# A change to a kernel

A Trainium2 kernel in Tile for eight cores. Each change is traced through the code before it is run; then its result is given, and at the end why.

## The inputs

From the reference program:

~~~python
D_MODEL = 2048
BATCH = 1
SEQ = 512
DEPTH = 1
GRID_W = 64
MIX_WIDTH = D_MODEL
MLA_HEADS = 8
MLA_NOPE = 128
MLA_ROPE = 64
MLA_V = 128
MLA_Q_RANK = 512
MLA_KV_RANK = 256
ROPE_THETA = 10000.0
NA_HEADS = 8
NA_HEAD_DIM = 128
NA_ROWS_MAX = 8
NA_COLS = 16
D_FF = 4 * D_MODEL
Q_BLOCK = 128
NORM_EPS = 1e-6
MLA_WIDTH = MLA_HEADS * MLA_V
NA_WIDTH = NA_HEADS * NA_HEAD_DIM
MLA_QK = MLA_NOPE + MLA_ROPE
IN_COLS = MLA_Q_RANK + MLA_KV_RANK + MLA_ROPE + 3 * NA_WIDTH
kernel_name = "hybrid_mla_natten_sqrelu_block"
_drawn_inputs = setup_float32
def setup_float32(seed: int = 0) -> dict:
    key = jax.random.key(0)
    ks = jax.random.split(key, 20)
    f32 = jnp.float32
    def nrm(k, shape, scale):
        return jax.random.normal(k, shape, f32) * scale
    def gain(k, n):
        return 1.0 + 0.02 * jax.random.normal(k, (DEPTH, n), f32)
    return {
        "x": jax.random.normal(ks[0], (BATCH, SEQ, D_MODEL), f32),
        "attn_norm_g": gain(ks[1], D_MODEL),
        "w_in": nrm(ks[2], (DEPTH, D_MODEL, IN_COLS), D_MODEL ** -0.5),
        "q_norm_g": gain(ks[3], MLA_Q_RANK),
        "w_uq": nrm(ks[4], (DEPTH, MLA_Q_RANK, MLA_HEADS * MLA_QK), MLA_Q_RANK ** -0.5),
        "kv_norm_g": gain(ks[5], MLA_KV_RANK),
        "w_ukv": nrm(ks[6], (DEPTH, MLA_KV_RANK, MLA_HEADS * (MLA_NOPE + MLA_V)), MLA_KV_RANK ** -0.5),
        "na_rpb": nrm(ks[7], (DEPTH, NA_HEADS, 2 * NA_ROWS_MAX - 1, 2 * NA_COLS - 1), 0.5),
        "mla_out_norm_g": gain(ks[8], MLA_WIDTH),
        "na_out_norm_g": gain(ks[9], NA_WIDTH),
        "w_out": nrm(ks[10], (DEPTH, MIX_WIDTH, D_MODEL), MIX_WIDTH ** -0.5),
        "mlp_norm_g": gain(ks[11], D_MODEL),
        "w_ff1": nrm(ks[12], (DEPTH, D_MODEL, D_FF), D_MODEL ** -0.5),
        "w_ff2": nrm(ks[13], (DEPTH, D_FF, D_MODEL), (1.5 * D_FF) ** -0.5),
        "final_norm_g": 1.0 + 0.02 * jax.random.normal(ks[14], (D_MODEL,), f32),
    }
def setup_float32(seed=0):
    import zlib
    import numpy as np
    out = dict(_drawn_inputs(seed))
    spreads = {}
    factors = {'q_norm_g': 5.861,
     'kv_norm_g': 3.314,
     'mla_out_norm_g': 5.713,
     'na_out_norm_g': 5.424,
     'mlp_norm_g': 4.31,
     'final_norm_g': 2.8}
    for name, (base, spread) in spreads.items():
        noise = np.random.default_rng([zlib.crc32(name.encode()), seed]).standard_normal(out[name].shape)
        drawn = base * np.exp(spread * noise) if base else spread * noise
        out[name] = __import__('jax').numpy.asarray(drawn.astype(out[name].dtype))
    for name, factor in factors.items():
        out[name] = (out[name] * factor).astype(out[name].dtype)
    return out
def setup_inputs():
    return {k: jnp.asarray(v).astype(jnp.bfloat16) for k, v in setup_float32(0).items()}
~~~

## The kernel

This version passes the check below.

~~~python
import numpy as np
import ml_dtypes
import concourse.bass as bass
from concourse import mybir
BF = mybir.dt.bfloat16
F32 = mybir.dt.float32
ACT = mybir.ActivationFunctionType
ALU = mybir.AluOpType
AX = mybir.AxisListType
ALL = ("core_a", "core_b", "hbm")
EPS = 1e-6
NEG = -1e30
def input_shard_spec():
    return {
        "w_uq": (None, None, ALL),
        "w_ukv": (None, None, ALL),
        "na_rpb": (None, ALL, None, None),
        "mla_out_norm_g": (None, ALL),
        "mlp_norm_g": (None, ALL),
        "na_out_norm_g": (None, ALL),
        "w_out": (None, None, ALL),
        "w_ff1": (None, None, ALL),
        "w_ff2": (None, ALL, None),
    }
def _constants():
    bf = ml_dtypes.bfloat16
    p = np.arange(128)
    ident = np.eye(128)
    flip = ((p[:, None] // 64 == p[None, :] // 64) & (p[:, None] % 64 + p[None, :] % 64 == 63)) * 1.0
    half = 32
    inv = 10000.0 ** (-np.arange(half, dtype=np.float64) / half)
    ang = inv[:, None] * np.arange(512)[None, :]
    cos64 = np.concatenate([np.cos(ang)] * 2, 0)
    sin64 = np.concatenate([np.sin(ang)] * 2, 0)
    cs = np.concatenate([cos64, sin64], 0)
    cos2 = np.concatenate([cos64, cos64], 0)
    sin2 = np.concatenate([sin64, sin64], 0)
    dup = np.zeros((128, 128))
    rot = np.zeros((128, 128))
    for m in range(128):
        k = m % 64
        dup[k, m] = 1.0
        if k < 32:
            rot[32 + k, m] = -1.0
        else:
            rot[k - 32, m] = 1.0
    c = p % 64
    start = np.clip(c - 8, 0, 48)
    cp = np.arange(64)
    inw = (cp[None, :] >= start[:, None]) & (cp[None, :] < start[:, None] + 16)
    mneg = np.where(inw, 0.0, NEG)
    sel = np.zeros((128, 64))
    for q in range(128):
        sel[q, q % 16] = 1.0
        sel[q, 48 + q % 16] = 1.0
    grp = (p[:, None] % 16 == p[None, :] % 16) * 1.0
    s2 = np.stack([p < 4, (p >= 4) & (p < 6)], 1) * 1.0
    skv = np.repeat(s2[:, 1:2], 128, 1)
    bfpack = np.concatenate([dup, rot, s2, skv, cos2, sin2, cs, flip, mneg, sel, grp], 1).astype(bf)
    return ident.astype(bf), bfpack
PACK = (("dup", 128), ("rot", 128), ("s2", 2), ("skv", 128), ("cos2", 512), ("sin2", 512), ("cs", 512),
        ("flip", 128), ("mneg", 64), ("sel", 64), ("grp", 128))
PACK0 = 386
PACKC = 1410
PACK1 = 1922
def kernel(tc, ins, outs):
    nc = tc.nc
    G = [list(range(8))]
    out = outs[0]
    ident_np, pack_np = _constants()
    ident_d = nc.inline_tensor(ident_np, name="ident_c")
    pack_d = nc.inline_tensor(pack_np, name="pack_c")
    NPK = pack_np.shape[1]
    pid = nc.sync.partition_id()
    pid_v = nc.vector.partition_id()
    pid_a = nc.scalar.partition_id()
    rpb_d = nc.dram_tensor("rpb_pad", [1, 576], BF)
    x3 = ins["x"][0].rearrange("(t p) d -> p t d", p=128)
    w_in = ins["w_in"][0]
    from contextlib import ExitStack
    def after(dma, other):
        tc.add_manual_dep(
            dma.ins, other.ins.name, mybir.DependencyInfo(mybir.DependencyClass.Sync, mybir.DependencyReason.DATA), reason="turn"
        )
    with ExitStack() as es:
        per = es.enter_context(tc.sbuf_pool(name="per", bufs=1))
        work = es.enter_context(tc.sbuf_pool(name="work", bufs=2))
        psA = es.enter_context(tc.psum_pool(name="psA", bufs=1))
        psS = es.enter_context(tc.psum_pool(name="psS", bufs=3))
        psT = es.enter_context(tc.psum_pool(name="psT", bufs=1))
        es.enter_context(tc.manual_schedule())
        arena = es.enter_context(tc.sbuf_pool(name="arena", bufs=1))
        def at(kb, shape, dt, name):
            return arena.tile(shape, dt, name=name, tag=name, offset=int(kb * 1024))
        nc.scalar.add_instruction(
            mybir.InstLoadActFuncSet(act_func_set_id=6, name=nc.get_next_instruction_name(), engine=mybir.EngineType.Activation)
        )
        tpp = psT.tile([128, 2, 512], BF, name="tpp")
        turns = [0]
        def turn():
            turns[0] ^= 1
            return tpp[:, turns[0], :]
        ident = per.tile([128, 128], BF, name="ident")
        pack = per.tile([128, NPK], BF, name="pack")
        off = 0
        pk = {}
        for n, wd in PACK:
            pk[n] = pack[:, off : off + wd]
            off += wd
        warm = at(40, [128, 512], BF, "warm")
        nc.vector.memset(warm[:], 0.0)
        ones = per.tile([128, 128], BF, name="ones")
        nc.vector.memset(ones[:], 1.0)
        eps = per.tile([128, 1], F32, name="eps")
        nc.vector.memset(eps[:], EPS)
        gT = per.tile([128, 32], F32, name="gT")
        gcol = per.tile([128, 1], F32, name="gcol")
        nc.vector.memset(gT[:], 1.0)
        nc.vector.tensor_copy(gcol[:], gT[:, bass.ds(pid_v + 16, 1)])
        m8 = per.tile([128, 8], F32, name="m8")
        last = per.tile([128, 1], F32, name="last")
        nc.vector.memset(m8[:], 0.0)
        nc.vector.memset(m8[:, 7:8], 1.0)
        nc.vector.tensor_copy(last[:], m8[:, bass.ds(pid_v, 1)])
        zero = per.tile([128, 1], F32, name="zero")
        nc.vector.memset(zero[:], 0.0)
        w1 = per.tile([128, 16, 1024], BF, name="w1")
        wo = at(72, [128, 16, 256], BF, "wo")
        lat_all = at(48, [128, 8, 512], BF, "lat_all")
        n_all = [at(56 + 4 * h, [128, 8, 256], BF, f"n_all{h}") for h in range(2)]
        a_all = [at(64 + 4 * h, [128, 8, 256], BF, f"a_all{h}") for h in range(2)]
        lss_all = per.tile([8, 512], BF, name="lss_all")
        nss_all = [per.tile([8, 256], BF, name=f"nss_all{h}") for h in range(2)]
        ass_all = per.tile([8, 512], BF, name="ass_all")
        x2T = [[per.tile([128, 8, 256], BF, name=f"x2T{h}{m}") for m in range(2)] for h in range(2)]
        x2r = [per.tile([128, 512], BF, name=f"x2r{h}") for h in range(2)]
        xss_all = per.tile([128, 8, 4], F32, name="xss_all")
        graw = per.tile([16, 128], BF, name="graw")
        graw2 = per.tile([32, 128], BF, name="graw2")
        g_fin = per.tile([128, 256], BF, name="g_fin")
        wuq = per.tile([128, 4, 256], BF, name="wuq")
        wukv = per.tile([128, 2, 256], BF, name="wukv")
        T2 = per.tile([128, 14, 64], BF, name="T2")
        T2r = per.tile([128, 468], BF, name="T2r")
        rp = per.tile([1, 576], BF, name="rp")
        xTo = per.tile([128, 2, 512], F32, name="xTo")
        xown = per.tile([128, 4, 256], BF, name="xown")
        ss = per.tile([128, 4, 4], F32, name="ss")
        rx = per.tile([128, 4], F32, name="rx")
        rb = per.tile([128, 512], F32, name="rb")
        def inv_rms(dst, src, n, bias=None):
            nc.scalar.activation(dst, src, ACT.Ln, bias=eps[:] if bias is None else bias, scale=1.0 / n)
            nc.scalar.activation(dst, dst, ACT.Exp, scale=-0.5)
        xn = at(0, [128, 4, 2048], BF, "xn")
        xT = at(16, [128, 16, 512], BF, "xT")
        wl = at(32, [128, 16, 128], BF, "wl")
        wqkv = [at(36 + 4 * j, [128, 16, 128], BF, f"wn{j}") for j in range(3)]
        nc.gpsimd.dma_start(out=graw[:], in_=ins["attn_norm_g"][0].rearrange("(k p) -> k p", p=128))
        nc.sync.dma_start(out=ident[:], in_=ident_d[:, :])
        nc.gpsimd.memset(graw2[:], 1.0)
        for name, lo, hi in (("q_norm_g", 16, 20), ("kv_norm_g", 20, 22), ("mla_out_norm_g", 24, 25), ("na_out_norm_g", 25, 26), ("mlp_norm_g", 26, 28)):
            nc.gpsimd.dma_start(out=graw2[lo:hi, :], in_=ins[name][0].rearrange("(k p) -> k p", p=128))
        c1 = tc.collective(
            replica_groups=G,
            shared_outs=[t[:] for t in (lat_all, lss_all, *n_all, *a_all, *nss_all, ass_all, *x2T[0], *x2T[1], *x2r, xss_all)],
            sems=17,
        )
        cc = c1.__enter__()
        slots = iter(cc.sems)
        nc.gpsimd.memset(rp[:], 0.0)
        nc.gpsimd.dma_start(out=rp[:, 48 : 48 + 465], in_=ins["na_rpb"][0, 0].rearrange("a b -> (a b)").rearrange("(o f) -> o f", o=1))
        nc.gpsimd.dma_start(out=rpb_d[:, :], in_=rp[:])
        def load_in(dst, col, lo, hi, eng=nc.sync, core=None):
            return eng.dma_start(
                out=dst[:, lo:hi, :],
                in_=w_in[lo * 128 : hi * 128, bass.ds((pid if core is None else core) * 128 + col, 128)].rearrange("(k p) e -> p k e", p=128),
            )
        load_in(wl, 0, 0, 4, nc.scalar, pid_a)
        for c in range(8):
            nc.sync.dma_start(out=xn[:, :, c * 256 : (c + 1) * 256], in_=x3[:, :, c * 256 : (c + 1) * 256])
            if c in (3, 5):
                load_in(wl, 0, 2 * c - 2, 2 * c + 2)
        load_in(wl, 0, 12, 14)
        load_in(wl, 0, 14, 16)
        uq3 = ins["w_uq"][0].rearrange("(k p) e -> p k e", p=128)
        load_in(wqkv[0], 832, 0, 8)
        nc.sync.dma_start(out=wuq[:, :, 0:192], in_=uq3)
        nc.sync.dma_start(out=pack[:, 0:PACK0], in_=pack_d[:, 0:PACK0])
        load_in(wqkv[0], 832, 8, 12)
        wps = psS.tile([128, 512], F32, name="wps", tag="S")
        for i in range(6):
            nc.tensor.matmul(wps[:], warm[:, 0:128], warm[:], start=True, stop=True)
        gps = turn()[:, 0:16]
        nc.tensor.transpose(gps, graw[:], ident[0:16, 0:16])
        nc.vector.tensor_copy(gT[:, 0:16], gps)
        zacc = psA.tile([128, 512], F32, name="zacc", tag="A0")
        def latent(k):
            nc.tensor.matmul(zacc[:], wl[:, k, :], xT[:, k, :], start=k == 0, stop=k == 15)
        def square_x(c, t):
            junk = work.tile([128, 512], BF, name="junk")
            nc.scalar.activation(junk[:], xn[:, t, c * 512 : (c + 1) * 512], ACT.Square, accum_out=ss[:, t, c : c + 1])
        for k in range(16):
            if k < 12:
                square_x(k // 4, k % 4)
            elif k >= 14:
                square_x(3, k - 14)
            tp = psS.tile([128, 512], BF, name="xtp", tag="S")
            for t in range(4):
                nc.tensor.transpose(tp[:, t * 128 : (t + 1) * 128], xn[:, t, k * 128 : (k + 1) * 128], ident[:])
            nc.vector.tensor_scalar(xT[:, k, :], tp[:], gT[:, k : k + 1], None, ALU.mult)
            if 2 <= k < 14:
                latent(k - 2)
            if k == 9:
                gps2 = turn()[:, 0:32]
                nc.tensor.transpose(gps2, graw2[:], ident[0:32, 0:32])
                nc.vector.tensor_copy(gT[:, 16:32], gps2[:, 16:32])
                nc.vector.tensor_copy(gcol[:], gT[:, bass.ds(pid_v + 16, 1)])
        for k in range(12, 16):
            latent(k)
        def bcast(dst, src, pat="R p f -> S p R f", rearrange=None):
            sem = next(slots)
            if rearrange is None:
                inc = cc.remote_dma_broadcast_einops(dst[:], src, remote_sem=sem, repeat=pat)
            else:
                inc = cc.remote_dma_broadcast_einops(dst[:], src, remote_sem=sem, rearrange=rearrange)
            trig = cc.last_trigger
            cc.wait_inc(sem, inc, acquire=[dst[:]])
            return trig
        zl = per.tile([128, 512], BF, name="zl")
        ms = per.tile([128, 4], F32, name="ms")
        zl_done = nc.vector.tensor_scalar(zl[:], zacc[:], gcol[:], None, ALU.mult)
        lat_sent = bcast(lat_all, zl[:])
        square_x(3, 2)
        square_x(3, 3)
        nc.vector.tensor_reduce(ms[:], ss[:], AX.X, ALU.add)
        zsq = per.tile([128, 512], BF, name="zsq")
        nc.scalar.activation(zsq[:], zacc[:], ACT.Square)
        zrp = psS.tile([128, 512], F32, name="zrp", tag="S")
        zrow = per.tile([1, 512], BF, name="zrow")
        def latent_row():
            nc.tensor.matmul(zrp[0:1, :], ones[:, 0:1], zsq[:], start=True, stop=True)
            d = nc.vector.tensor_copy(zrow[:], zrp[0:1, :])
            bcast(lss_all, zrow[:], "R p f -> S (R p) f")
            return d
        qT = per.tile([128, 512], BF, name="qT")
        kT = per.tile([128, 512], BF, name="kT")
        nv = per.tile([128, 4, 128], BF, name="nv")
        qacc = psA.tile([128, 512], F32, name="qacc", tag="A1")
        def proj(acc, j, lo, hi):
            for k in range(lo, hi):
                nc.tensor.matmul(acc[:], wqkv[j][:, k, :], xT[:, k, :], start=k == 0, stop=k == 15)
        proj(qacc, 0, 0, 6)
        inv_rms(rx[:], ms[:], 2048)
        zrow_done = latent_row()
        seq = []
        def load(out_, in_, gate=None, depth=2):
            d = nc.sync.dma_start(out=out_, in_=in_)
            if gate is not None:
                after(d, gate)
            if len(seq) >= depth:
                after(d, seq[-depth])
            seq.append(d)
            return d
        after(nc.sync.dma_start(out=wukv[:], in_=ins["w_ukv"][0].rearrange("(k p) e -> p k e", p=128)), zrow_done)
        nc.sync.dma_start(out=pack[:, PACK0:PACKC], in_=pack_d[:, PACK0:PACKC])
        load_in(wqkv[0], 832, 12, 16)
        nc.sync.dma_start(out=pack[:, PACKC:PACK1], in_=pack_d[:, PACKC:PACK1])
        for i in range(2):
            load_in(wqkv[1], 832 + 1024, 8 * i, 8 * i + 8)
        nc.sync.dma_start(out=pack[:, PACK1:NPK], in_=pack_d[:, PACK1:NPK])
        for r2_ in range(2):
            base = rpb_d[:, :]
            src = bass.AP(tensor=base.tensor, offset=(1 - r2_) * 31, ap=[[1, 64], [1, 468]])
            nc.sync.dma_start(out=T2r[r2_ * 64 : (r2_ + 1) * 64], in_=src)
        for i in range(2):
            load_in(wqkv[2], 832 + 2048, 8 * i, 8 * i + 8)
        nc.sync.dma_start(out=xown[:], in_=x3[:, :, bass.ds(pid * 256, 256)])
        wo3 = ins["w_out"][0].rearrange("(k p) e -> p k e", p=128)
        for i in range(2):
            load(wo[:, 8 * i : 8 * i + 8, :], wo3[:, 8 * i : 8 * i + 8, :])
        load(g_fin[:], bass.AP(tensor=ins["final_norm_g"], offset=0, ap=[[256, 8], [0, 16], [1, 256]]))
        g_dir = per.tile([128, 128], BF, name="g_dir")
        load(g_dir[:], bass.AP(tensor=ins["final_norm_g"], offset=1920, ap=[[0, 128], [1, 128]]))
        def load_w1(b, gate=None):
            for i in range(2):
                load(
                    w1[:, 8 * i : 8 * i + 8, b * 256 : (b + 1) * 256],
                    ins["w_ff1"][0, i * 1024 : (i + 1) * 1024, b * 256 : (b + 1) * 256].rearrange("(k p) e -> p k e", p=128),
                    gate,
                )
        exq = per.tile([128, 4], F32, name="exq")
        nc.vector.tensor_scalar(exq[:], ms[:], EPS / 2048, EPS * EPS, ALU.mult, ALU.add)
        exb = per.tile([128, 4], BF, name="exb")
        nc.vector.tensor_scalar(exb[:], exq[:], 256.0, None, ALU.mult)
        rxh = per.tile([128, 2, 4], BF, name="rxh")
        nc.vector.tensor_copy(rxh[:, 0, :], rx[:])
        nc.vector.tensor_tensor(rxh[:, 1, :], rx[:], rxh[:, 0, :], ALU.subtract)
        def spread(col):
            return col.broadcast_to([128, 128])
        proj(qacc, 0, 6, 11)
        rps = psS.tile([128, 512], F32, name="rps", tag="S")
        for t in range(4):
            for j in range(2):
                nc.tensor.matmul(rps[:, t * 128 : (t + 1) * 128], spread(rxh[:, j, t : t + 1]), ident[:], start=t == 0 and j == 0, stop=t == 3 and j == 1, skip_group_check=True)
        nc.scalar.copy(rb[:], rps[:])
        kvb = psA.tile([128, 512], F32, name="kvb", tag="A0")
        for t in range(4):
            nc.tensor.matmul(kvb[:, t * 128 : (t + 1) * 128], spread(exb[:, t : t + 1]), ident[:], start=t == 0, stop=False, skip_group_check=True)
        proj(qacc, 0, 11, 12)
        def own_x(m):
            tp = psS.tile([128, 512], BF, name="xtp", tag="S")
            for t in range(4):
                nc.tensor.transpose(tp[:, t * 128 : (t + 1) * 128], xown[:, t, m * 128 : (m + 1) * 128], ident[:])
            nc.vector.tensor_copy(xTo[:, m, :], tp[:])
        nc.vector.tensor_scalar(wuq[:, :, 192:224], wuq[:, :, 160:192], -1.0, None, ALU.mult)
        nc.vector.tensor_copy(wuq[:, :, 224:256], wuq[:, :, 128:160])
        qn = at(8, [128, 512], BF, "qn")
        qr = at(9, [128, 512], BF, "qr")
        kn = at(10, [128, 512], BF, "kn")
        mv = at(11, [128, 4, 128], BF, "mv")
        krope = at(12, [128, 512], BF, "krope")
        k1 = at(32, [128, 512], F32, "k1")
        k2 = at(34, [128, 512], F32, "k2")
        kx = psS.tile([128, 512], F32, name="kx", tag="S")
        nc.tensor.matmul(kx[:], pk["dup"][0:64, :], lat_all[0:64, 6, :], start=True, stop=True)
        kr = psS.tile([128, 512], F32, name="kr", tag="S")
        nc.tensor.matmul(kr[:], pk["rot"][0:64, :], lat_all[0:64, 6, :], start=True, stop=True)
        nc.vector.tensor_tensor(k1[:], kx[:], pk["cos2"], ALU.mult)
        nc.vector.tensor_tensor(k2[:], kr[:], pk["sin2"], ALU.mult)
        nc.vector.tensor_tensor(k1[:], k1[:], k2[:], ALU.add)
        nc.tensor.matmul(kvb[:], pk["skv"][0:8, :], lss_all[:], start=False, stop=True, skip_group_check=True)
        rkvb = at(0, [128, 512], F32, "rkvb")
        inv_rms(rkvb[:], kvb[:], 256, bias=zero[:])
        qps = psA.tile([128, 512], F32, name="qps", tag="A2")
        for k in range(4):
            nc.tensor.matmul(qps[:], wuq[:, k, 0:128], lat_all[:, k, :], start=k == 0, stop=k == 3)
        nc.scalar.copy(qn[:], qps[:])
        kps = psA.tile([128, 512], F32, name="kps", tag="A3")
        for k in range(2):
            nc.tensor.matmul(kps[:], wukv[:, k, 0:128], lat_all[:, 4 + k, :], start=k == 0, stop=k == 1)
        nc.vector.tensor_tensor(kn[:], kps[:], rkvb[:], ALU.mult)
        nc.vector.tensor_tensor(krope[:], k1[:], rb[:], ALU.mult)
        stp = psS.tile([128, 8], F32, name="stp", tag="S")
        for t in range(4):
            nc.tensor.matmul(stp[:, 2 * t : 2 * t + 2], lss_all[:, t * 128 : (t + 1) * 128], pk["s2"][0:8, :], start=True, stop=True)
        rq = per.tile([128, 2, 4], F32, name="rq")
        st3 = stp[:].rearrange("p (t j) -> p j t", j=2)
        nc.vector.scalar_tensor_tensor(rq[:, 0, :], st3[:, 0, :], 1.0 / 512, exq[:], ALU.mult, ALU.add)
        nc.vector.scalar_tensor_tensor(rq[:, 1, :], st3[:, 1, :], 1.0 / 256, exq[:], ALU.mult, ALU.add)
        inv_rms(rq[:], rq[:], 1, bias=zero[:])
        q2ps = psS.tile([128, 512], F32, name="q2ps", tag="S")
        for k in range(4):
            nc.tensor.matmul(q2ps[:], wuq[:, k, 128:256], lat_all[:, k, :], start=k == 0, stop=k == 3)
        nc.vector.tensor_tensor(qr[:], q2ps[:], pk["cs"], ALU.mult)
        nc.vector.tensor_scalar(rq[:, 0, :], rq[:, 0, :], 192 ** -0.5, None, ALU.mult)
        vps = psA.tile([128, 512], F32, name="vps", tag="A2")
        for t in range(4):
            for k in range(2):
                nc.tensor.matmul(vps[:, t * 128 : (t + 1) * 128], lat_all[:, 4 + k, t * 128 : (t + 1) * 128], wukv[:, k, 128:256], start=k == 0, stop=k == 1)
        for t in range(4):
            nc.scalar.activation(mv[:, t, :], vps[:, t * 128 : (t + 1) * 128], ACT.Copy, scale=rq[:, 1, t : t + 1])
        PTm = at(0, [128, 4, 512], BF, "PTm")
        PTn = at(4, [128, 4, 512], BF, "PTn")
        Pt = {}
        def softmax(sps, key, scale):
            nm = work.tile([128, 1], F32, name="nm", bufs=4)
            nc.vector.tensor_reduce(nm[:], sps[:], AX.X, ALU.max, negate=True)
            P = work.tile([128, 512], BF, name="P", bufs=3)
            sm = work.tile([128, 1], F32, name="sm", bufs=4)
            nc.vector.tensor_tensor(nm[:], nm[:], scale, ALU.mult)
            nc.scalar.activation(P[:], sps[:], ACT.Exp, bias=nm[:], scale=scale, accum_out=sm[:])
            Pt[key] = (P, sm)
        def S_m(i):
            sps = psS.tile([128, 512], F32, name="sps", tag="S")
            nc.tensor.matmul(sps[:], qn[:, i * 128 : (i + 1) * 128], kn[:], start=True, stop=False)
            nc.tensor.matmul(sps[:], qr[:, i * 128 : (i + 1) * 128], krope[:], start=False, stop=True)
            softmax(sps, ("m", i), scale=rq[:, 0, i : i + 1])
        def S_n(i):
            sps = psS.tile([128, 512], F32, name="sps", tag="S")
            nc.tensor.matmul(sps[:], qT[:, i * 128 : (i + 1) * 128], kT[:], start=True, stop=True)
            nm = work.tile([128, 1], F32, name="nm", bufs=4)
            neg = at(34 - 2 * (i % 2), [128, 512], F32, f"neg{i}")
            nc.vector.tensor_tensor_reduce(
                neg[:], sps[:], T2[:, 6 - 2 * i : 14 - 2 * i, :].rearrange("p a b -> p (a b)"), -1.0, 1e38, ALU.add, ALU.min, nm[:]
            )
            P = work.tile([128, 512], BF, name="P", bufs=3)
            sm = work.tile([128, 1], F32, name="sm", bufs=4)
            nc.scalar.activation(P[:], neg[:], ACT.Exp, bias=nm[:], scale=-1.0, accum_out=sm[:])
            Pt["n", i] = (P, sm)
        def B(kind, i):
            P, sm = Pt[kind, i]
            rs = work.tile([128, 1], F32, name="rs")
            nc.vector.reciprocal(rs[:], sm[:])
            nc.vector.tensor_scalar(P[:], P[:], rs[:], None, ALU.mult)
        def Tr(kind, i):
            P, sm = Pt.pop((kind, i))
            PT = PTm if kind == "m" else PTn
            tp = turn()
            for k in range(4):
                nc.tensor.transpose(tp[:, k * 128 : (k + 1) * 128], P[:, k * 128 : (k + 1) * 128], ident[:])
            nc.scalar.copy(PT[:, :, i * 128 : (i + 1) * 128], tp.rearrange("p (k q) -> p k q", k=4))
        sqs = {}
        msq = per.tile([128, 512], BF, name="msq")
        def PV(kind, h, tag):
            v, PT, g, dst = (mv, PTm, gT[:, 24:25], a_all[h]) if kind == "m" else (nv, PTn, gT[:, 25:26], n_all[h])
            ops = psA.tile([128, 256], F32, name=f"{kind}ps", tag=tag)
            for k in range(4):
                nc.tensor.matmul(ops[:], v[:, k, :], PT[:, k, h * 256 : h * 256 + 256], start=k == 0, stop=k == 3)
            oT = per.tile([128, 256], BF, name=f"{kind}T{h}")
            nc.vector.tensor_scalar(oT[:], ops[:], g, None, ALU.mult)
            if kind == "m":
                sq = msq[:, h * 256 : (h + 1) * 256]
            else:
                sq = per.tile([128, 256], BF, name=f"nsq{h}")[:]
            nc.scalar.activation(sq, ops[:], ACT.Square)
            sqs[kind, h] = sq
            return bcast(dst, oT[:])
        def Row(sq, dst, n, name):
            sps = psS.tile([128, n], F32, name="sps", tag="S")
            nc.tensor.matmul(sps[0:1, :], ones[:, 0:1], sq, start=True, stop=True)
            row = per.tile([1, n], BF, name=name)
            nc.vector.tensor_copy(row[:], sps[0:1, :])
            bcast(dst, row[:], "R p f -> S (R p) f")
        def vproj(lo, hi):
            for k in range(lo, hi):
                for t in range(4):
                    nc.tensor.matmul(vacc[:, t * 128 : (t + 1) * 128], xT[:, k, t * 128 : (t + 1) * 128], wqkv[2][:, k, :], start=(k == 0 and t == 0), stop=(k == 15 and t == 3), skip_group_check=True)
        def row_rms(rows, name, n=256):
            bps = psS.tile([128, n], F32, name="sps", tag="S")
            nc.tensor.matmul(bps[:], ones[0:8, :], rows[:], start=True, stop=True)
            r = per.tile([128, n], F32, name=name)
            inv_rms(r[:], bps[:], 1024)
            return r
        def wide(r):
            return r.unsqueeze(1).broadcast_to([128, 2, 256])
        def out_am(psa, h, m):
            for k in range(8):
                nc.tensor.matmul(psa[:, m, :], wo[:, k, m * 128 : (m + 1) * 128], a_all[h][:, k, :], start=k == 0, stop=k == 7)
        def base_x(h, psa, rab):
            t1 = work.tile([128, 2, 256], F32, name="t1")
            nc.vector.tensor_tensor(t1[:], psa[:], wide(rab), ALU.mult)
            b_ = at(40 + 2 * h, [128, 2, 256], F32, f"bx{h}")
            nc.vector.tensor_tensor(b_[:], t1[:], xTo[:, :, h * 256 : (h + 1) * 256], ALU.add)
            return b_
        def out_n(h, tags, rnb):
            x2f = at(44 + 2 * h, [128, 2, 256], F32, f"x2f{h}")
            x2g = per.tile([128, 2, 256], BF, name=f"x2g{h}")
            for m in range(2):
                ps = psA.tile([128, 256], F32, name="psn", tag=tags[m])
                for k in range(8):
                    nc.tensor.matmul(ps[:], wo[:, 8 + k, m * 128 : (m + 1) * 128], n_all[h][:, k, :], start=k == 0, stop=k == 7)
                t2 = work.tile([128, 256], F32, name="t2")
                nc.vector.tensor_tensor(t2[:], ps[:], rnb[:], ALU.mult)
                nc.vector.tensor_tensor(x2f[:, m, :], t2[:], bx[h][:, m, :], ALU.add)
                nc.scalar.activation(x2g[:, m, :], x2f[:, m, :], ACT.Copy, scale=gT[:, 26 + m : 27 + m])
                sent = bcast(x2T[h][m], x2g[:, m, :])
            return x2f, sent
        x2d = per.tile([128, 128], BF, name="x2d")
        x2qs = []
        x2bs = []
        def own_x2(h, x2f):
            x2b = per.tile([128, 2, 256], BF, name=f"x2b{h}")
            x2q = per.tile([128, 2, 256], BF, name=f"x2q{h}")
            nc.vector.tensor_copy(x2b[:], x2f[:])
            nc.scalar.activation(x2q[:], x2f[:], ACT.Square)
            x2qs.append(x2q)
            x2bs.append(x2b)
        def send_x2(h):
            tp = psS.tile([128, 512], BF, name="xtp", tag="S")
            for t in range(2):
                for m in range(2):
                    nc.tensor.transpose(tp[:, t * 256 + m * 128 : t * 256 + m * 128 + 128], x2bs[h][:, m, t * 128 : (t + 1) * 128], ident[:])
            x2n = per.tile([128, 512], BF, name=f"x2n{h}")
            nc.vector.tensor_copy(x2n[:], tp[:])
            if h == 1:
                nc.vector.tensor_scalar(x2d[:], x2n[:, 384:512], last[:], None, ALU.mult)
            bcast(x2r[h], x2n[:], rearrange="R (S p) f -> S (R p) f")
        bx = [None] * 2
        proj(qacc, 0, 12, 16)
        S_m(0)
        kacc = psA.tile([128, 512], F32, name="kacc", tag="A0")
        proj(kacc, 1, 0, 1)
        S_m(1)
        proj(kacc, 1, 1, 2)
        S_m(2)
        proj(kacc, 1, 2, 8)
        B("m", 0)
        Tr("m", 0)
        nc.vector.scalar_tensor_tensor(qT[:], qacc[:], 128 ** -0.5, rb[:], ALU.mult, ALU.mult)
        proj(kacc, 1, 8, 11)
        B("m", 1)
        Tr("m", 1)
        B("m", 2)
        S_m(3)
        proj(kacc, 1, 11, 12)
        Tr("m", 2)
        tfp = psS.tile([128, 468], F32, name="tfp", tag="S")
        nc.tensor.matmul(tfp[:], pk["flip"], T2r[:], start=True, stop=True)
        T2f = at(32, [128, 468], BF, "T2f")
        nc.scalar.copy(T2f[:], tfp[:])
        win = T2f[:]
        win = bass.AP(tensor=win.tensor, offset=win.offset, ap=[win.ap[0], [31, 14], [1, 64]])
        nc.gpsimd.tensor_tensor(T2[:], win, pk["mneg"].unsqueeze(1).broadcast_to([128, 14, 64]), ALU.add)
        PV("m", 0, "A1")
        proj(kacc, 1, 12, 16)
        B("m", 3)
        nc.vector.tensor_tensor(kT[:], kacc[:], rb[:], ALU.mult)
        vacc = psA.tile([128, 512], F32, name="vacc", tag="A2")
        vproj(0, 1)
        Tr("m", 3)
        vproj(1, 4)
        S_n(0)
        S_n(1)
        PV("m", 1, "A3")
        vproj(4, 6)
        B("n", 0)
        S_n(2)
        B("n", 1)
        vproj(6, 12)
        Tr("n", 0)
        S_n(3)
        vproj(12, 13)
        Row(msq[:], ass_all, 512, "mrow")
        load_w1(0)
        B("n", 2)
        own_x(0)
        Tr("n", 1)
        vproj(13, 15)
        B("n", 3)
        own_x(1)
        Tr("n", 2)
        vproj(15, 16)
        nc.vector.tensor_tensor(
            nv[:], vacc[:].rearrange("p (t e) -> p t e", t=4), rx[:].unsqueeze(2).broadcast_to([128, 4, 128]), ALU.mult
        )
        psa0 = psA.tile([128, 2, 256], F32, name="psa", tag="A1")
        out_am(psa0, 0, 0)
        Tr("n", 3)
        PV("n", 0, "A0")
        rab = row_rms(ass_all, "rab", 512)
        out_am(psa0, 0, 1)
        Row(sqs["n", 0], nss_all[0], 256, "nrow0")
        PV("n", 1, "A3")
        psa1 = psA.tile([128, 2, 256], F32, name="psa", tag="A2")
        out_am(psa1, 1, 0)
        bx[0] = base_x(0, psa0, rab[:, 0:256])
        Row(sqs["n", 1], nss_all[1], 256, "nrow1")
        load_w1(1)
        rnb0 = row_rms(nss_all[0], "rnb0")
        x2f0, x2_sent0 = out_n(0, ("A0", "A3"), rnb0)
        out_am(psa1, 1, 1)
        bx[1] = base_x(1, psa1, rab[:, 256:512])
        rnb1 = row_rms(nss_all[1], "rnb1")
        x2f1, x2_sent1 = out_n(1, ("A1", "A2"), rnb1)
        load_w1(2, x2_sent0)
        load_w1(3, x2_sent1)
        own_x2(0, x2f0)
        own_x2(1, x2f1)
        w2 = at(0, [128, 8, 2048], BF, "w2")
        w23 = ins["w_ff2"][0].rearrange("(k p) e -> p k e", p=128)
        for c in range(4):
            for i in range(2):
                load(w2[:, 4 * i : 4 * i + 4, c * 512 : (c + 1) * 512], w23[:, 4 * i : 4 * i + 4, c * 512 : (c + 1) * 512])
        hT = at(32, [128, 8, 512], BF, "hT")
        recv = [at(48 + 4 * t, [128, 8, 256] if t < 2 else [128, 2048], BF, f"recv{t}") for t in range(4)]
        fin = [at(64 + 4 * t, [128, 8, 256], BF, f"fin{t}") for t in range(4)]
        dirs = at(40, [128, 8, 128], BF, "dirs")
        res = at(44, [128, 2048], BF, "res")
        zs_all = per.tile([128, 9], F32, name="zs_all")
        ff = 2
        def bank(shape):
            nonlocal ff
            ff += 1
            return psA.tile(shape, F32, name="ffp", tag=f"A{ff % 4}")
        for h in range(2):
            for g in range(2):
                if g == 0 and h == 0:
                    pss = [psS.tile([128, 256], F32, name="ffs", tag="S") for _ in range(3)]
                    pss += [psA.tile([128, 256], F32, name="ffp", tag="A0")]
                else:
                    pss = [bank([128, 256]) for _ in range(4)]
                order = [(q, m) for m in range(2) for q in range(4)] if h == 0 and g == 0 else [(q, m) for q in range(4) for m in range(2)]
                for q, m in order:
                    mt = 4 * g + q
                    ps = pss[q]
                    for k in range(8):
                        nc.tensor.matmul(ps[:], w1[:, 2 * k + m, mt * 128 : (mt + 1) * 128], x2T[h][m][:, k, :], start=m == 0 and k == 0, stop=m == 1 and k == 7)
                    if m == 1:
                        rl = work.tile([128, 256], F32, name="rl")
                        nc.scalar.activation(rl[:], ps[:], ACT.Relu)
                        nc.vector.tensor_tensor(hT[:, mt, h * 256 : (h + 1) * 256], rl[:], rl[:], ALU.mult)
                if h == 0 and g == 0:
                    send_x2(0)
                    send_x2(1)
                    xsp = psS.tile([128, 4], F32, name="xsp", tag="S")
                    for t in range(4):
                        for m in range(2):
                            nc.tensor.matmul(xsp[:, t : t + 1], x2qs[t // 2][:, m, (t % 2) * 128 : (t % 2) * 128 + 128], ones[:, 0:1], start=m == 0, stop=m == 1)
                    xss = per.tile([128, 4], F32, name="xss")
                    nc.vector.tensor_copy(xss[:], xsp[:])
                    bcast(xss_all, xss[:])
                    c1.__exit__(None, None, None)
        r2 = per.tile([128, 4], F32, name="r2")
        nc.vector.tensor_reduce(r2[:], xss_all[:].rearrange("p r t -> p t r"), AX.X, ALU.add)
        nc.vector.tensor_scalar(r2[:], r2[:], 1.0 / 2048, EPS, ALU.mult, ALU.add)
        nc.vector.reciprocal(r2[:], r2[:])
        c2 = tc.collective(replica_groups=G, shared_outs=[r[:] for r in recv] + [f[:] for f in fin] + [dirs[:], zs_all[:, 0:8]], sems=18)
        cc = c2.__enter__()
        s2 = cc.sems
        zt_ = {}
        def residual(t):
            z = psS.tile([128, 256], F32, name="z", tag="S")
            for half in range(2):
                col = (t % 2) * 256 + half * 128
                nc.tensor.matmul(
                    z[:, half * 128 : half * 128 + 128], (identm if t == 3 and half else ident)[:], x2r[t // 2][:, col : col + 128],
                    start=half == 0, stop=False, skip_group_check=True,
                )
            zt_[t] = z
        def arrive(t, lo, hi):
            z = zt_[t]
            for half in range(2):
                for c in range(lo, hi):
                    n = 128 if t == 3 and c == 3 and half else 256
                    nc.tensor.matmul(
                        z[32 * c : 32 * c + 32, 0:n], pk["sel"][:, 32 * half : 32 * half + 32],
                        recv[t][:, c * 512 + half * 256 : c * 512 + half * 256 + n], start=False, stop=half == 1, skip_group_check=True,
                    )
        identm = at(43.5, [128, 128], BF, "identm")
        nc.gpsimd.tensor_copy(identm[:], ident[:])
        nc.gpsimd.memset(identm[:, 112:128], 0.0)
        def summed(t):
            zf = work.tile([128, 256], F32, name="zf")
            nc.vector.tensor_reduce(zf[:], recv[t][:].rearrange("p r f -> p f r"), AX.X, ALU.add)
            nc.vector.tensor_tensor(zf[:], zf[:], x2r[0][:, t * 256 : t * 256 + 256], ALU.add)
            zt_[t] = zf
        def exchange(t, i, lo, hi):
            sem = s2[2 * t + i]
            if t < 2:
                n = (hi - lo) // 256
                dst = recv[t][lo // 16 : hi // 16, :, :]
                inc = cc.remote_dma_broadcast_einops(dst, y[:, lo:hi], remote_sem=sem, rearrange="R (S p) (c f) -> S (c p) R f", sizes={"c": n})
            else:
                dst = recv[t][:, lo:hi]
                inc = cc.remote_dma_broadcast_einops(dst, y[:, lo:hi], remote_sem=sem, rearrange="R (S p) f -> S (R p) f")
            cc.wait_inc(sem, inc, acquire=[dst])
        def squares(t):
            junk = work.tile([128, 256], BF, name="zjunk")
            zs = work.tile([128, 1], F32, name="zs")
            zg = work.tile([128, 256], F32, name="zg")
            nc.scalar.activation(junk[:], zt_[t][:], ACT.Square, accum_out=zs[:])
            zp = work.tile([128, 2], BF, name="zp")
            nc.vector.tensor_copy(zp[:, 0:1], zs[:])
            nc.vector.tensor_tensor(zp[:, 1:2], zs[:], zp[:, 0:1], ALU.subtract)
            nc.vector.tensor_tensor(zg[:], zt_[t][:], g_fin[:], ALU.mult)
            return zp, zg
        def finish(t, zs_zg):
            zs, zg = zs_zg
            zt = psS.tile([128, 1], F32, name="zt", tag="S")
            for j in range(2):
                nc.tensor.matmul(zt[:, 0:1], pk["grp"], zs[:, j : j + 1], start=j == 0, stop=j == 1)
            rf = work.tile([128, 1], F32, name="rf")
            inv_rms(rf[:], zt[:, 0:1], 2048)
            o = work.tile([128, 256], BF, name="o")
            nc.scalar.activation(o[:], zg[:], ACT.Copy, scale=rf[:])
            return o
        def gather(t, o):
            sem = s2[9 + t]
            inc = cc.remote_dma_broadcast_einops(fin[t][:], o[:], remote_sem=sem, repeat="R (c p) f -> S (R p) c f", sizes={"c": 8})
            cc.wait_inc(sem, inc, acquire=[fin[t][:]])
            if t < 2:
                store(t, 0, 8)
            else:
                store(t, 0, 4)
        def store(t, lo, hi):
            return nc.sync.dma_start(
                out=out[0, t * 128 : t * 128 + 128, lo * 256 : hi * 256], in_=fin[t][:, lo:hi, :].rearrange("p c f -> p (c f)")
            )
        def spread_last(dst, src, sem, pat, **kw):
            inc = cc.remote_dma_broadcast_einops(dst, src, remote_sem=sem, repeat=pat, **kw)
            cc.wait_inc(sem, inc, acquire=[dst])
        for t in range(4):
            y = work.tile([128, 2048], BF, name="y")
            pieces = (2, 4) if t < 3 else (2, 3, 4)
            lo = 0
            for c in range(4):
                if t == 3 and c == 3:
                    for lo_, hi_ in ((1536, 1792), (1792, 1920)):
                        ps = bank([128, hi_ - lo_])
                        for k in range(8):
                            nc.tensor.matmul(ps[:], hT[:, k, 384:512], w2[:, k, lo_:hi_], start=k == 0, stop=k == 7)
                        if lo_ == 1536:
                            nc.scalar.activation(y[:, lo_:hi_], ps[:], ACT.Copy, scale=r2[:, 3:4])
                        else:
                            nc.vector.tensor_scalar(y[:, lo_:hi_], ps[:], r2[:, 3:4], None, ALU.mult)
                    exchange(3, 2, 1536, 1920)
                    psd = bank([128, 128])
                    for k in range(8):
                        nc.tensor.matmul(psd[:], hT[:, k, 384:512], w2[:, k, 1920:2048], start=k == 0, stop=k == 7)
                    yd = at(42, [128, 128], BF, "yd")
                    yd_done = nc.vector.scalar_tensor_tensor(yd[:], psd[:], r2[:, 3:4], x2d[:], ALU.mult, ALU.add)
                    spread_last(dirs[:], yd[:], s2[16], "R p f -> S p R f")
                    after(store(2, 4, 8), yd_done)
                    continue
                ps = bank([128, 512])
                for k in range(8):
                    if 0 < t < 3 and c == 3 and k == 0:
                        gather(t - 1, finish(t - 1, zs))
                    if t == 3 and c == 1 and k == 3:
                        gather(2, finish(2, zs))
                    nc.tensor.matmul(ps[:], hT[:, k, t * 128 : (t + 1) * 128], w2[:, k, c * 512 : (c + 1) * 512], start=k == 0, stop=k == 7)
                sl = slice(c * 512, (c + 1) * 512)
                if (c + (t == 3 and c < 2)) % 2 == 0:
                    nc.scalar.activation(y[:, sl], ps[:], ACT.Copy, scale=r2[:, t : t + 1])
                else:
                    nc.vector.tensor_scalar(y[:, sl], ps[:], r2[:, t : t + 1], None, ALU.mult)
                if c + 1 in pieces:
                    exchange(t, pieces.index(c + 1), lo * 512, (c + 1) * 512)
                    lo = c + 1
                if 0 < t < 3 and c == 0:
                    summed(t - 1)
                    zs = squares(t - 1)
                if t == 3 and c == 0:
                    arrive(2, 0, 4)
                    zs = squares(2)
            if t == 2:
                residual(t)
        residual(3)
        arrive(3, 0, 3)
        arrive(3, 3, 4)
        junk = work.tile([128, 256], BF, name="zjunk")
        zs3 = per.tile([128, 1], F32, name="zs3")
        o3 = work.tile([128, 256], BF, name="o")
        nc.scalar.activation(junk[:], zt_[3][:], ACT.Square, accum_out=zs3[:])
        nc.vector.tensor_tensor(o3[:], zt_[3][:], g_fin[:], ALU.mult)
        spread_last(zs_all[:, 0:8], zs3[:], s2[17], "R (c p) f -> S (R p) (c f)", sizes={"c": 8})
        for i in range(4):
            spread_last(fin[3][:, 2 * i : 2 * i + 2, :], o3[32 * i : 32 * i + 32, :], s2[12 + i], "R (c p) f -> S (R p) c f", sizes={"c": 2})
        zd = bank([128, 128])
        for r in range(8):
            nc.tensor.matmul(zd[:], ident[:], dirs[:, r, :], start=r == 0, stop=r == 7)
        djunk = at(42.5, [128, 128], BF, "djunk")
        nc.scalar.activation(djunk[:], zd[:], ACT.Square, accum_out=zs_all[:, 8:9])
        zdg = at(43, [128, 128], F32, "zdg")
        base = per.tile([128, 1], F32, name="base")
        nc.vector.tensor_reduce(base[:], zs_all[:, 0:8], AX.X, ALU.add)
        nc.vector.tensor_scalar(base[:], base[:], 1.0 / 2048, EPS, ALU.mult, ALU.add)
        rf3 = per.tile([128, 1], F32, name="rf3")
        inv_rms(rf3[:], zs_all[:, 8:9], 2048, bias=base[:])
        nc.vector.tensor_tensor(zdg[:], zd[:], g_dir[:], ALU.mult)
        flat = fin[3][:].rearrange("p c f -> p (c f)")
        for i in range(4):
            lo, hi = 512 * i, min(512 * i + 512, 1920)
            if i == 1:
                nc.scalar.activation(res[:, lo:hi], flat[:, lo:hi], ACT.Copy, scale=rf3[:])
            else:
                nc.vector.tensor_scalar(res[:, lo:hi], flat[:, lo:hi], rf3[:], None, ALU.mult)
            if i == 3:
                nc.vector.tensor_scalar(res[:, 1920:2048], zdg[:], rf3[:], None, ALU.mult)
            eng = nc.scalar if i % 2 else nc.sync
            eng.dma_start(out=out[0, 384:512, 512 * i : 512 * i + 512], in_=res[:, 512 * i : 512 * i + 512])
        c2.__exit__(None, None, None)
~~~

## The check

Each version is built for the chip and then run in the instruction-level simulator with its race detector on. The run must end, and the outputs must be finite and agree with the reference within bounds. A version can fail by a data race, a semaphore race, a deadlock, NaN or inf, wrong values, a read of memory that it has not written, or a refusal by the build. The simulator fills memory that was never written with NaN and refuses most reads of bytes that still belong to an earlier tile. Tile gives a tile its slot at its first write; tiles of one tag take their slots in the order in which the code first writes them, while other ready work may be reordered; a deadlock over slots is found when the kernel is built. The race detector takes semaphore waits and drains, with what follows from them, as order. Queue order serves between TensorE's matmuls and transposes, except in the row-tile case below; on another engine it does not order a compute instruction's write after an earlier compute instruction's read, whatever the distance. It also counts as data races, when nothing orders them, two engines on one PSUM bank and 32-partition quadrant, reads included; two matmuls from different row tiles of one tiling mode into one bank and quadrant; and two Pool instructions in which different Q7 cores both read or both write the same 16 partitions, the cores being counted from each operand's start partition. A wait on an engine's compute instruction covers its earlier compute instructions. Most reads of SBUF or PSUM bytes last written under another tensor's name are refused, padding included.

## Change 1, to the kernel above

~~~diff
--- before.py
+++ after.py
@@ -119,6 +119,8 @@
         nc.vector.tensor_copy(gcol[:], gT[:, bass.ds(pid_v + 16, 1)])
         m8 = per.tile([128, 8], F32, name="m8")
         last = per.tile([128, 1], F32, name="last")
+        one8 = per.tile([128, 8], F32, name="one8")
+        nc.vector.memset(one8[:], 1.0)
         nc.vector.memset(m8[:], 0.0)
         nc.vector.memset(m8[:, 7:8], 1.0)
         nc.vector.tensor_copy(last[:], m8[:, bass.ds(pid_v, 1)])
@@ -648,7 +650,7 @@
             junk = work.tile([128, 256], BF, name="zjunk")
             zs = work.tile([128, 1], F32, name="zs")
             zg = work.tile([128, 256], F32, name="zg")
-            nc.scalar.activation(junk[:], zt_[t][:], ACT.Square, accum_out=zs[:])
+            nc.scalar.activation(junk[:], zt_[t][:], ACT.Square, scale=2048 ** -0.5, accum_out=zs[:])
             zp = work.tile([128, 2], BF, name="zp")
             nc.vector.tensor_copy(zp[:, 0:1], zs[:])
             nc.vector.tensor_tensor(zp[:, 1:2], zs[:], zp[:, 0:1], ALU.subtract)
@@ -660,7 +662,9 @@
             for j in range(2):
                 nc.tensor.matmul(zt[:, 0:1], pk["grp"], zs[:, j : j + 1], start=j == 0, stop=j == 1)
             rf = work.tile([128, 1], F32, name="rf")
-            inv_rms(rf[:], zt[:, 0:1], 2048)
+            zc = work.tile([128, 1], F32, name="zc")
+            nc.vector.tensor_copy(zc[:], zt[:, 0:1])
+            nc.gpsimd.tensor_scalar(rf[:], zc[:], EPS, -0.5, ALU.add, ALU.pow)
             o = work.tile([128, 256], BF, name="o")
             nc.scalar.activation(o[:], zg[:], ACT.Copy, scale=rf[:])
             return o
@@ -731,7 +735,7 @@
         junk = work.tile([128, 256], BF, name="zjunk")
         zs3 = per.tile([128, 1], F32, name="zs3")
         o3 = work.tile([128, 256], BF, name="o")
-        nc.scalar.activation(junk[:], zt_[3][:], ACT.Square, accum_out=zs3[:])
+        nc.scalar.activation(junk[:], zt_[3][:], ACT.Square, scale=2048 ** -0.5, accum_out=zs3[:])
         nc.vector.tensor_tensor(o3[:], zt_[3][:], g_fin[:], ALU.mult)
         spread_last(zs_all[:, 0:8], zs3[:], s2[17], "R (c p) f -> S (R p) (c f)", sizes={"c": 8})
         for i in range(4):
@@ -740,14 +744,13 @@
         for r in range(8):
             nc.tensor.matmul(zd[:], ident[:], dirs[:, r, :], start=r == 0, stop=r == 7)
         djunk = at(42.5, [128, 128], BF, "djunk")
-        nc.scalar.activation(djunk[:], zd[:], ACT.Square, accum_out=zs_all[:, 8:9])
+        nc.scalar.activation(djunk[:], zd[:], ACT.Square, scale=2048 ** -0.5, accum_out=zs_all[:, 8:9])
         zdg = at(43, [128, 128], F32, "zdg")
         base = per.tile([128, 1], F32, name="base")
-        nc.vector.tensor_reduce(base[:], zs_all[:, 0:8], AX.X, ALU.add)
-        nc.vector.tensor_scalar(base[:], base[:], 1.0 / 2048, EPS, ALU.mult, ALU.add)
+        bjunk = per.tile([128, 8], F32, name="bjunk")
+        nc.vector.tensor_tensor_reduce(bjunk[:], zs_all[:, 0:8], one8[:], 1.0, EPS, ALU.mult, ALU.add, base[:])
         rf3 = per.tile([128, 1], F32, name="rf3")
-        inv_rms(rf3[:], zs_all[:, 8:9], 2048, bias=base[:])
-        nc.vector.tensor_tensor(zdg[:], zd[:], g_dir[:], ALU.mult)
+        nc.gpsimd.tensor_scalar(rf3[:], zs_all[:, 8:9], base[:], -0.5, ALU.add, ALU.pow)
         flat = fin[3][:].rearrange("p c f -> p (c f)")
         for i in range(4):
             lo, hi = 512 * i, min(512 * i + 512, 1920)
@@ -755,6 +758,8 @@
                 nc.scalar.activation(res[:, lo:hi], flat[:, lo:hi], ACT.Copy, scale=rf3[:])
             else:
                 nc.vector.tensor_scalar(res[:, lo:hi], flat[:, lo:hi], rf3[:], None, ALU.mult)
+            if i == 0:
+                nc.vector.tensor_tensor(zdg[:], zd[:], g_dir[:], ALU.mult)
             if i == 3:
                 nc.vector.tensor_scalar(res[:, 1920:2048], zdg[:], rf3[:], None, ALU.mult)
             eng = nc.scalar if i % 2 else nc.sync
~~~

### Trace

1. The diff, hunk by hunk.
 - Setup: new `one8` [128, 8] F32 in `per`, set to 1.0 by VectorE.
 - `squares`: the Square ACTIVATE gains `scale=2048 ** -0.5`; `zs` changes meaning.
 - `finish`: `inv_rms` out of PSUM becomes a VectorE copy `zt` -> `zc` (new work tag, 2 slots) and a Pool `tensor_scalar` add/pow into `rf`.
 - `zs3`: the same scale.
 - Tail: the same scale on `zs_all[:, 8:9]`; two VectorE ops become one `tensor_tensor_reduce` into `base` with new scratch `bjunk`; `inv_rms` becomes a Pool add/pow into `rf3`; the `zdg` product leaves its place.
 - Store loop: the `zdg` product returns at `i == 0`.

2. `one8`. `nc.vector.memset(one8[:], 1.0)` writes all 8 columns on 128 partitions, and the only reader is the tail reduce. Name and extent match. `one8` and `bjunk` add 32 bytes each per partition and `zc` 4 bytes in each of 2 slots, before padding; growth is small.

3. Scaling in `squares`. ScalarE computes func(scale * in + bias), so each element becomes z²/2048 and `zs` holds the row piece's sum divided by 2048. Does every consumer expect that? `zp[:, 0:1]` is the bf16 head and `zp[:, 1:2]` the remainder; bf16 keeps fp32's exponent range, so the split loses nothing by the power-of-two factor. `zg` multiplies `zt_[t]`, not the junk square, so it is unscaled. `grp` adds the 8 rows with equal p % 16, giving 8 × 256 = 2048 columns: the mean square. The old code divided by 2048 inside `inv_rms`; that division is gone, so the factor is applied exactly once.

4. The pow in `finish`. `tensor_scalar(rf, zc, EPS, -0.5, add, pow)` gives (mean + EPS)^-0.5. The old path was Exp(-0.5 · Ln(sum/2048 + EPS)), the same quantity. The base is positive, so pow has no NaN case.

5. Engine and memory legality in `finish`. Pool cannot touch PSUM, as the Trainium skill's PSUM page states. `zt` is PSUM, but `nc.vector.tensor_copy(zc[:], zt[:, 0:1])` reads it, and Pool sees only `zc` and `rf`, both SBUF. Both scalars are fp32 immediates. The Trainium skill does not say which ALU ops Pool's `tensor_scalar` takes; no printed line shows a refusal of pow there, so that stays a small open risk.

6. Slots and order in `finish`. Trips: t=1 c=3 calls finish(0), t=2 c=3 finish(1), t=3 c=1 k=3 finish(2). `zc` and `rf` use slots 0, 1, 0. Does the third Pool write to `rf` slot 0 overtake ScalarE's first read? Tile's release of the slot depends on all accessors, the ScalarE Copy among them, and it generates the wait. `zt` uses one of psS's three slots; at finish(2) the other live psS tile can be `z` of residual(2), whose readers in squares(2) were emitted at c=0. No slot cycle: the copy needs the two matmuls, which need `zp`, already ahead in VectorE's stream, and at finish(2) also the release of `zc` slot 0 after Pool's read in finish(0), which is emitted earlier.

7. Could Pool now block inside a communication cycle? The code of the `cc` triggers and waits is not printed. At t=2, c=3 the exchange(2, 0) emitted at c=1 needs y, `hT`, `w2` and `r2`, none of which depends on finish(1). At t=3, exchange(3, 0), emitted after c=1, follows finish(2), whose inputs come from exchange(2, ·), issued earlier on every core. gather(t) needs `rf(t)` and is emitted after it. Even if every wait stood on Pool, each one emitted ahead of a pow is met by sends emitted earlier than that pow on the peer; no cycle follows from the printed order.

8. Two Pool instructions on different cores. The pows start at partition 0 over 128 partitions, as do `identm`'s copy and memset. Core k serves the same 16 partitions for each operand, so no two cores share a block.

9. Tail sums. `zs3` carries 1/2048, `spread_last` shares it into `zs_all[:, 0:8]`, and `zs_all[:, 8:9]` gets the scaled sum of the last 128 columns. The earlier call `tensor_tensor_reduce(neg, sps, T2, -1.0, 1e38, ALU.add, ALU.min, nm)` fixes the argument order: output, two inputs, scale, initial value, two ops, accumulator. Here the initial value is EPS, so base = EPS + Σ zs · 1.0. Is EPS added twice? `rf3` takes `base[:]` and -0.5 only, so once. `o3` still multiplies the raw `zt_[3]`.

10. Operands of the tail. `bjunk` and `base` are F32, so no low-precision accumulation. Both reduce inputs are SBUF starting at partition 0, hence one quadrant; the VectorE hang condition requires different quadrants. `base` is a [128, 1] F32 pointer scalar, `zs_all[:, 8:9]` is SBUF F32, `rf3` SBUF.

11. Waits across engines. Pool's `rf3` reads ScalarE's accumulator column and VectorE's `base`; Tile tracks both as reads after writes. Columns 0:8 are still acquired by `cc.wait_inc(sem, inc, acquire=[dst])` before the reduce. The removed `inv_rms` took no other wait with it, and `rf3`'s readers on ScalarE and VectorE depend on the Pool write directly.

12. The moved `zdg`. It is written at i=0 after `res[:, 0:512]` and read at i=3, `res[:, 1920:2048]`. `zd` is still live, as Tile's release of it depends on all accessors, this read among them, and its ScalarE Square is ordered against the VectorE read by Tile's same-bank tracking. `zdg` spans 43 to 43.5 KiB, `identm` begins at 43.5, `djunk` ends at 42.75: no overlap. At i=3 hi is 1920, so `flat` supplies 384 columns and `zdg` the last 128.

13. Weighing. The arithmetic stays equivalent, PSUM is kept away from Pool, and every new name is written before it is read. The riskiest new access is Pool's read of the statistic produced in PSUM, closed by `nc.vector.tensor_copy(zc[:], zt[:, 0:1])`. What remains is a possible builder refusal of pow on Pool, which no line supports. The forecast is a pass.

Verdict before the run: it passes the check (chance of passing: 85 in 100).

### Result

The version was refused by the build.

~~~text
AssertionError: tensor_scalar on nc.gpsimd: op0=add and op1=pow must each be one of bypass, add, subtract, mult, max, min, is_equal, is_gt, is_ge, is_le, is_lt, the Pool engine's TENSOR_SCALAR op set (neuron-cc: NCC_IXCG966 "Instruction engine check failed (Pool)"; a bit-vector op pair is a Vector-engine-only form there, NCC_IBIR766). not_equal and the bit-vector ops run on nc.vector.tensor_scalar; divide, pow, mod and abs_max on neither engine's tensor_scalar
~~~

## Why change 1 failed

Another version passed the same check. Against the failing version (the hunks that bear on the fault; 3 others are left out):

~~~diff
--- before.py
+++ after.py
@@ -662,9 +662,7 @@
             for j in range(2):
                 nc.tensor.matmul(zt[:, 0:1], pk["grp"], zs[:, j : j + 1], start=j == 0, stop=j == 1)
             rf = work.tile([128, 1], F32, name="rf")
-            zc = work.tile([128, 1], F32, name="zc")
-            nc.vector.tensor_copy(zc[:], zt[:, 0:1])
-            nc.gpsimd.tensor_scalar(rf[:], zc[:], EPS, -0.5, ALU.add, ALU.pow)
+            inv_rms(rf[:], zt[:, 0:1], 2048)
             o = work.tile([128, 256], BF, name="o")
             nc.scalar.activation(o[:], zg[:], ACT.Copy, scale=rf[:])
             return o
@@ -744,13 +742,14 @@
         for r in range(8):
             nc.tensor.matmul(zd[:], ident[:], dirs[:, r, :], start=r == 0, stop=r == 7)
         djunk = at(42.5, [128, 128], BF, "djunk")
-        nc.scalar.activation(djunk[:], zd[:], ACT.Square, scale=2048 ** -0.5, accum_out=zs_all[:, 8:9])
+        nc.scalar.activation(djunk[:], zd[:], ACT.Square, accum_out=zs_all[:, 8:9])
         zdg = at(43, [128, 128], F32, "zdg")
         base = per.tile([128, 1], F32, name="base")
         bjunk = per.tile([128, 8], F32, name="bjunk")
-        nc.vector.tensor_tensor_reduce(bjunk[:], zs_all[:, 0:8], one8[:], 1.0, EPS, ALU.mult, ALU.add, base[:])
+        nc.vector.tensor_tensor_reduce(bjunk[:], zs_all[:, 0:8], one8[:], 1.0 / 2048, EPS, ALU.mult, ALU.add, base[:])
         rf3 = per.tile([128, 1], F32, name="rf3")
-        nc.gpsimd.tensor_scalar(rf3[:], zs_all[:, 8:9], base[:], -0.5, ALU.add, ALU.pow)
+        inv_rms(rf3[:], zs_all[:, 8:9], 2048, bias=base[:])
+        nc.vector.tensor_tensor(zdg[:], zd[:], g_dir[:], ALU.mult)
         flat = fin[3][:].rearrange("p c f -> p (c f)")
         for i in range(4):
             lo, hi = 512 * i, min(512 * i + 512, 1920)
~~~

The rule comes from the message: a `tensor_scalar` on `nc.gpsimd` may take only bypass, add, subtract, mult, max, min and five of the comparisons, and `pow` is on neither Pool's nor VectorE's `tensor_scalar`. Two added lines break it with the same op pair: `nc.gpsimd.tensor_scalar(rf[:], zc[:], EPS, -0.5, ALU.add, ALU.pow)` in `finish`, and the tail's `nc.gpsimd.tensor_scalar(rf3[:], zs_all[:, 8:9], base[:], -0.5, ALU.add, ALU.pow)`. Here `op0=add` is allowed and `op1=pow` is not.

The message does not say which line raised it. Likely it is the one in `finish`, since `finish(0)` runs at t=1, c=3, well before the tail is traced.

The repair deletes both lines and returns to `inv_rms`, which forms the power on ScalarE as Ln and then Exp with `scale=-0.5`. That is a cure, because no `pow` remains. The Square scale on `zs_all[:, 8:9]` goes back only to match `inv_rms`, which divides by 2048 itself; the hunks for the other two Square scales are not printed. The fused reduce into `base` stays, with the factor moved into `1.0 / 2048`, so that operation was not at fault. The place of the `zdg` product does not bear on the refusal.

On a chip. The build refuses this version, so no program exists and nothing reaches a chip.

The trace in hindsight. Step 5 stood in front of the cause and let it go: "no printed line shows a refusal of pow there, so that stays a small open risk". The lack of a printed refusal was counted in the change's favour. Step 4 had already treated `pow` as settled by asking only whether its base is positive, which is a question of values and not of legality. Step 13 repeated the discount.

The op pair is printed in full in both added lines, so the engine's op set alone decided the matter. The printed code gave a caution too: Pool's only arithmetic elsewhere is `nc.gpsimd.tensor_tensor` with `ALU.add`, and every inverse root goes through `inv_rms` with Ln and Exp. Step 10 checked the tail's dtypes and memories but never its ops.

The arithmetic of steps 3 and 9 holds up on a recount; the scaled sums were not run.

To carry over. When a change moves a function onto Pool's `tensor_scalar`, check each ALU op against that engine's op set before its arithmetic. By the message, `pow` is in neither Pool's nor VectorE's `tensor_scalar`, so swapping between those two engines does not make it legal.
